# A change to a kernel

A Trainium2 kernel in raw Bass. Each change is traced through the code before it is run; then its result is given, and at the end why.

## The inputs

From the reference program:

~~~python
D_MODEL = 1024
BATCH = 1
SEQ = 1024
DEPTH = 1
DEC_BATCH = 8
DEC_SEQ = 1
PAST_LEN = 4096
PAGE_SIZE = 128
R_HEADS = 8
R_HEAD = 64
D_R = R_HEADS * R_HEAD
W_LORA = 64
A_LORA = 64
D_SHIFT = 3 * D_R + W_LORA + A_LORA
RWKV_SPLITS = (D_R, 2 * D_R, 3 * D_R, 3 * D_R + W_LORA)
RWKV_GN_EPS = 64e-5
N_HEADS = 8
N_KV = 2
HEAD_DIM = 64
D_N = N_HEADS * HEAD_DIM
D_KV = N_KV * HEAD_DIM
CMP_LEN = 32
CMP_STRIDE = 16
CMP_RATIO = CMP_LEN // CMP_STRIDE
SEL_BLOCK = 64
SEL_RATIO = SEL_BLOCK // CMP_STRIDE
N_SELECT = 16
WINDOW = 512
Q_BLOCK = 128
N_BRANCH = 3
P_DIM = 256
NORM_EPS = 1e-6
IN_SIZES = (D_SHIFT, D_R, D_N, D_KV, D_KV, D_KV, D_KV, D_KV, D_KV, N_BRANCH * N_HEADS, D_N, 2 * D_MODEL)
IN_SPLITS = tuple(int(c) for c in np.cumsum(IN_SIZES)[:-1])
D_IN = sum(IN_SIZES)
kernel_name = 'hybrid_rwkv7_nsa_decode_step'
~~~

The reference program's inputs, by name, type and shape:

~~~text
x_prompt: float32 [1, 1024, 1024]
x_sample: float32 [8, 1, 1024]
cache_k_cmp: float32 [1, 320, 128, 2, 64]
cache_v_cmp: float32 [1, 320, 128, 2, 64]
cache_k_sel: float32 [1, 320, 128, 2, 64]
cache_v_sel: float32 [1, 320, 128, 2, 64]
cache_k_win: float32 [1, 8, 512, 2, 64]
cache_v_win: float32 [1, 8, 512, 2, 64]
state_wkv: float32 [1, 8, 8, 64, 64]
state_shift: float32 [1, 8, 1664]
page_table: int32 [8, 32]
p_prompt: float32 [1, 1, 1024, 256]
p_sample: float32 [1, 8, 1, 256]
norm_g: float32 [1, 1024]
w_in: float32 [1, 1024, 6040]
rwkv_mu: float32 [1, 1664]
rwkv_w0: float32 [1, 512]
rwkv_wB: float32 [1, 64, 512]
rwkv_a0: float32 [1, 512]
rwkv_aB: float32 [1, 64, 512]
rwkv_k_k: float32 [1, 512]
rwkv_k_a: float32 [1, 512]
rwkv_r_k: float32 [1, 8, 64]
rwkv_ln_w: float32 [1, 512]
rwkv_ln_b: float32 [1, 512]
cmp_w1: float32 [1, 2, 2, 16, 64, 64]
cmp_b1: float32 [1, 2, 64]
cmp_w2: float32 [1, 2, 64, 64]
proj_r: float32 [1, 512, 1024]
proj_n: float32 [1, 512, 1024]
w_out: float32 [1, 1024, 1024]
w_pe: float32 [1, 256, 1024]
pe_norm_g: float32 [1, 1024]
w_pg: float32 [1, 1024, 1024]
final_norm_g: float32 [1024]
~~~

## The kernel

This version passes the check below. Parts that the changes do not touch are left out, as marked.

~~~python
import itertools
from contextlib import ExitStack
import concourse.bass as bass
from concourse import mybir
F32 = mybir.dt.float32
I32 = mybir.dt.int32
ALU = mybir.AluOpType
ACT = mybir.ActivationFunctionType
AX = mybir.AxisListType
P = 128
D = 1024
KC = D // P
NP = 1024
NB = 8
NT = NP // P
# ... lines 16 to 23 left out
OFF_KV = OFF_Q + DR
KVW = 6 * 128 + 24
OFF_ZGN = OFF_KV + KVW
OFF_MGR = OFF_ZGN + DR
OFF_MGN = OFF_MGR + D
# ... lines 29 to 45 left out
class Stage(ExitStack):
# ... lines 47 to 49 left out
    def sem(self, name):
        self.sems.append(self.nc.alloc_semaphore(name))
# ... lines 52 to 66 left out
def bc(ap, axis, n):
    a = ap.unsqueeze(axis)
    shape = list(a.shape)
# ... lines 70 to 74 left out
def sample_step(nc, k, x, o, ctx):
    NR = NB * 8
    def sb(name, shape):
        return ctx.enter_context(nc.sbuf_tensor(name, shape, F32))
    HH = HD // 2
    state = sb("s_state", [2 * NR, 2, HH, HD])
    S, T = state[:, 0], state[:, 1]
# ... lines 82 to 198 left out
def project_tokens(nc, k, x, o):
# ... lines 200 to 202 left out
    with Stage(nc) as ctx:
        def sb(name, shape):
            return ctx.enter_context(nc.sbuf_tensor(name, shape, F32))
# ... lines 206 to 214 left out
        first, hid = (small[0:HD, n * 4 * NCMP:(n + 1) * 4 * NCMP].rearrange("p (a g c) -> p a g c", a=2, g=2) for n in range(2))
# ... lines 216 to 221 left out
        paged, pt_ps, ix_ps, rt_ps, gated, rest = (ctx.sem(n) for n in (
# ... lines 223 to 240 left out
        def _(sp):
            def weights(dst, kh, h, sem):
                for c in range(0, 4, 2):
                    r = (4 * kh + c) * P
                    lo = OFF_KV + h * half
                    sp.dma_start(dst[:, c:c + 2, :], x.w_in[0, r:r + 2 * P, lo:lo + half].rearrange("(c p) n -> p c n", p=P)
# ... lines 247 to 289 left out
        def _(pe):
            def turn_rows(t):
# ... lines 292 to 303 left out
                for n, (tile, slot) in enumerate([(i, 0), (i, 1)] if kind == "cmp" else
# ... lines 305 to 374 left out
            pe.wait_ge(rest, 2)
# ... lines 376 to 378 left out
            for j in range(16):
                if j == CW1_SPLIT:
                    pe.wait_ge(in_cwb, 16 * 8)
                for kv in range(2):
                    for g in range(2):
                        h = slice(g * HD, (g + 1) * HD)
                        part, at = (w1[0], j) if j < CW1_SPLIT else (w1[1], j - CW1_SPLIT)
                        for u in range(2):
                            last = nc.tensor.matmul(k.ps[u * HD:(u + 1) * HD, g, kv * nch:(kv + 1) * nch], part[h, kv, at, u, :],
# ... lines 388 to 398 left out
            for g in range(2):
                h = slice(g * HD, (g + 1) * HD)
                nc.tensor.matmul(k.ps[h, 2, 0:NCMP], w2[:, 0, :], hid[:, 0, g, :], start=True, stop=True)
                last = nc.tensor.matmul(k.ps[0:NCMP, 3, g * HD:(g + 1) * HD], hid[:, 1, g, :], w2[:, 1, :],
# ... lines 403 to 406 left out
        def _(act):
# ... lines 408 to 444 left out
            for kv in range(2):
                nc.scalar.activation(first[:, kv, :, :], k.ps[0:HD, 0:2, kv * nch:kv * nch + NCMP], ACT.Identity,
# ... lines 447 to 450 left out
            nc.scalar.activation(k.kcT[:], k.ps[:, 2, 0:NCMP], ACT.Copy).then_inc(od, 1)
            nc.scalar.activation(k.vc[:], k.ps[0:NCMP, 3, 0:P], ACT.Copy).then_inc(od, 1)
        @block.vector
        def _(dve):
# ... lines 455 to 460 left out
            nc.vector.tensor_tensor(k.q_s[:], k.qT[:, :, NP:TT], bc(k.tab["q_unscale"][:], 2, NB), ALU.mult).then_inc(rest, 1)
# ... lines 462 to 493 left out
            last.then_inc(rest, 1)
# ... lines 495 to 500 left out
            for kv in range(2):
                nc.vector.tensor_tensor(hid[:, kv, :, :], k.ps[HD:P, 0:2, kv * nch + 1:(kv + 1) * nch],
                                        first[:, kv, :, :], ALU.add).then_inc(hd_, 1)
            dve.wait_ge(rt_ps, 1)
            nc.vector.tensor_copy(k.rowT_s[:], k.ps[:, 4, 0:4 * NB].rearrange("p (a b) -> p a b", b=NB)).then_inc(rest, 1)
            one.join(dve)
            dve.wait_ge(gated, 2)
            nc.vector.tensor_scalar(k.gates[:, 0, 0:8], k.gates[:, 0, 0:8], k.tab["seen"][:, 0:1], None, ALU.mult).then_inc(rest, 1)
# ... lines 509 to 555 left out
def project_input(nc, k, x, o):
# ... lines 557 to 560 left out
    with Stage(nc) as ctx:
        def sb(name, shape):
            return ctx.enter_context(nc.sbuf_tensor(name, shape, F32))
# ... lines 564 to 599 left out
        def load_vec(queue, row):
            col, src = row
            n, width = src.shape
            queue.dma_start(rows[col:col + n, 0:width], src).then_inc(in_vec, 16)
# ... lines 604 to 650 left out
        def _(pool):
# ... lines 652 to 660 left out
            for n, t in enumerate(Z_TILES[:-1]):
# ... lines 662 to 778 left out
        def _(act):
# ... lines 780 to 808 left out
            for u, (n, g) in enumerate(order):
# ... lines 810 to 814 left out
            for p in range(Z_PAIRS):
# ... lines 816 to 823 left out
                for j, t in enumerate((a, b)):
# ... lines 825 to 944 left out
NU = 2 * NPAIR
# ... lines 946 to 959 left out
def load_side(sp, w, sems, w_rows, i):
    at = 0
    for first, width in side_columns(i // 3)[i % 3]:
        sp.dma_start(w[:, i % 2, :, at:at + width], w_rows[:, :, first:first + width]).then_inc(sems[i % 2], 16)
        at += width
def side_landed(i):
    return 16 * sum(len(side_columns(n // 3)[n % 3]) for n in range(i % 2, i + 1, 2))
def side_at(m, slot):
# ... lines 968 to 970 left out
    if m == 0:
        return early + sum(SIDE_FIRST[:slot])
    before = early + sum(SIDE_FIRST) + (m - 1) * sum(SIDE_SLOTS)
    n = before + sum((SIDE_LAST if m == NU else SIDE_SLOTS)[:slot])
    return SIDE_TOTAL if m == NU and slot == len(SIDE_LAST) else n
def rwkv_prompt(nc, k, x, o):
    with Stage(nc) as ctx:
        w, s = Named(), Named()
        def sb(name, shape):
            return ctx.enter_context(nc.sbuf_tensor(name, shape, F32))
# ... lines 981 to 1061 left out
        def _(pe):
# ... lines 1063 to 1084 left out
            def lora(m):
# ... lines 1086 to 1090 left out
                for f in range(2):
                    for e, (bank, sem) in enumerate(((b0, s.lw), (b1, s.la))):
# ... lines 1093 to 1185 left out
            for m in range(NU):
                z, first, after = m % 2, m % 2 * 8, m + 1 < NU
# ... lines 1188 to 1209 left out
                for hq, he, q, e, cp, c in chunks():
                    if q:
                        for n, h in enumerate((he, half(1 - e))):
# ... lines 1213 to 1318 left out
                for cp in range(4):
                    for n, (lhs, rhs) in enumerate(((w.B[:], w.WQ[:, :, :, 1, :]), (w.K[:], w.V[:]))):
# ... lines 1321 to 1331 left out
                for cp in range(4):
                    for n, (lhs, rhs) in enumerate(((w.WQ[:, :, :, 1, :], w.Gbr[:]), (w.V[:], w.Gkr[:]))):
# ... lines 1334 to 1340 left out
                for c in range(8):
                    pe.wait_ge(s.s_out, 8 * m + m // 2 + 1 + c)
                    for q in range(2):
                        last = nc.tensor.matmul(k.ps[half(q), 0, c * HD:(c + 1) * HD], w.MT[half(q), c % 2, c // 2, :],
                                                w.SC[half(q), first + c, :], start=True, stop=True)
# ... lines 1346 to 1350 left out
                for c in range(8):
                    for q in range(2):
                        last = nc.tensor.matmul(k.ps[half(q), 2 + c % 2, c // 2 * HD:(c // 2 + 1) * HD],
                                                w.SC[half(q), first + c, :], w.Rs[half(q), c % 2, c // 2, :],
# ... lines 1355 to 1584 left out
        def _(dve):
# ... lines 1586 to 1706 left out
            for m in range(NU):
# ... lines 1708 to 1758 left out
                        side_odd(2 * m + 1)
                    if n < 4:
                        dve.wait_ge(s.x, 4 * m + n + 1)
                        nc.vector.tensor_copy(w.X[:].rearrange("p (q c) n -> p q (c n)", q=2), k.ps[:, 4:6, 0:256]
                                              ).then_inc(s.x_out, 1)
                    if n == 2 and m:
                        o_recip(m - 1)
                    if n == 4 and after:
                        k_normed(m + 1)
                dve.wait_ge(s.wq, m + 1)
                nc.vector.tensor_copy(w.WQ[:, 1].rearrange("p c a n -> p (c a n)"), k.ps[:, 3, :]).then_inc(s.wq_out, 1)
                if after:
                    a_decayed(m + 1)
                    b_grown(m + 1)
                if m == 0:
                    dve.wait_ge(s.s_bon, 1)
                    nc.vector.tensor_tensor(k.bon_s[:], k.ps[:, 4, 0:NPAIR * NB].rearrange("p (a b) -> p a b", b=NB), z_s[:, 8:12, :],
                                            ALU.mult).then_inc(s.s_dve, 1)
                dve.wait_ge(s.mn, m + 1)
                dve.wait_ge(s.endsd, m + 1)
                def evens(lo):
                    return k.ps[:, 0:2, lo:lo + 256].rearrange("p e (c n) -> p e c n", n=HD)
                nc.vector.tensor_tensor(w.MT, evens(0), over(k.tab["ident2"][:], 2, 4), ALU.add).then_inc(s.mnr_out, 1)
                nc.vector.tensor_tensor(w.Ns, evens(256), bc(w.ends[:, z, :].rearrange("p (c e) -> p e c", e=2), 3, HD),
                                        ALU.mult).then_inc(s.mnr_out, 1)
                if m == 0:
                    side_odd(1)
                dve.wait_ge(s.mnr_out, 3 * m + 2)
                for c in range(8):
                    dve.wait_ge(s.step, 8 * m + c + 1)
                    nc.vector.scalar_tensor_tensor(out=w.SC[:, z * 8 + c + 1, :], in0=k.ps[:, 0, c * HD:(c + 1) * HD],
                                                   scalar=w.ends[:, z, c:c + 1], in1=w.Ns[:, c % 2, c // 2, :], op0=ALU.mult,
                                                   op1=ALU.add).then_inc(s.s_out, 1)
                    if c == 0:
                        dve.wait_ge(s.mnr, m + 1)
                        nc.vector.tensor_tensor(w.Rs, k.ps[:, 2:4, 256:512].rearrange("p e (c n) -> p e c n", n=HD),
                                                w.RA[:, z, 0, :, :].rearrange("p (c e) n -> p e c n", e=2),
                                                ALU.add).then_inc(s.mnr_out, 1)
                    if c == 1 and m:
                        o_scaled(m - 1)
                    if c == 2 and after:
                        bonus(m + 1)
                    if c == 4 and m:
                        o_gated(m - 1)
                side_odd(2 * m + 2)
                if m + 2 < NU:
                    scan(m + 2)
                if z:
                    dve.wait_ge(s.st, m // 2 + 1)
                    nc.vector.tensor_copy(k.wkv[:, m - 1:m + 1, :], k.ps[0:HD, 1, 0:P].rearrange("p (q n) -> p q n", n=HD)
                                          ).then_inc(s.st_out, 1)
                if m + 2 < NU:
                    k_scale(m + 2)
            centre(NU - 1)
            var_eps(NU - 1)
            o_recip(NU - 1)
            o_normed(NU - 1)
            o_scaled(NU - 1)
            o_gated(NU - 1)
            side_last()
CW1_SPLIT = 7
def cmp_w1_views(k, pattern, **sizes):
    return [part[:].rearrange(pattern, j=n, u=2, e=HD, **sizes) for part, n in zip(k.cw1, (CW1_SPLIT, 16 - CW1_SPLIT))]
def load_cmp_weights(sp, x, w1, lo, hi, sem):
    n = 0
    for half in range(2):
        for kv in range(2):
            for u in range(2):
                sp.dma_start(w1[half * HD:(half + 1) * HD, kv, :, u, :],
                             x.cmp_w1[0, kv, u, lo:hi].rearrange("j d e -> d j e")).then_inc(sem, 16)
                n += 1
    return n
NCMP = NP // 16 - 1
W_SEL, W_WIN, W_CMP = NP, 640, 120
AT_RING, AT_LEAD, AT_GROUP, AT_SLOTS = 6912, 4, 4, 5
AT_ORDER = ((0, 4, 7, 1, 6, 2, 5, 3), (7, 0, 6, 4, 5, 1, 3, 2))
AT_SHORT_FIRST = (4, 5, 6)
AT_SPARE, AT_INPUT = AT_RING + 2 * NP, AT_RING + 2 * NP + KC * TT
AT_FIRST_INPUT, AT_LAST_INPUT = 4, 26
class PromptPlan:
# ... lines 1839 to 1854 stand in the diff
                    if sum(q[3] for q in s) + part[3] <= 512:
                        s.append(part)
                        break
# ... lines 1858 to 1864 stand in the diff
            for br in (1, 2, 0):
                self.pieces += [(w, br, t) for t in range(self.tiles(2 * w, br))]
                self.last_of[w, br] = len(self.pieces) - 1
            self.last_piece.append(len(self.pieces) - 1)
        self.events, queue, waiting = [], [], []
        ready = 0
        for s in range(0, len(self.steps), 2):
            for t in range(s, min(s + 2, len(self.steps))):
                self.events.append(("S", t))
            queue, waiting, ready = self.turns(s + 1, queue, waiting, ready)
        while ready < self.N // 2 or queue or waiting:
            self.events.append(("R", len(self.events)))
            queue, waiting, ready = self.turns(len(self.steps) + AT_LEAD, queue, waiting, ready)
        where = {e: p for p, e in enumerate(self.events)}
        self.place, self.freed, taken, self.last_input = {}, {}, [], 0
        for n in range(self.N):
            for br in self.by_need(n):
                first = where["S", self.first_step(n, br)]
                last = self.last_of[n // 2, br]
                for g in range(2):
                    w = self.width(n, br)
                    held = [q for q in taken if where["T", q[2]] >= first]
                    at = min(self.room(n, w, held), key=lambda a: (self.newest(a, w, taken), a))
                    over = [q[2] for q in taken if q[0] < at + w and at < q[1]]
                    self.place[n, br, g] = at
                    self.freed[n, br, g] = max(over) if over else None
                    taken = [q for q in taken if not (q[0] < at + w and at < q[1])] + [(at, at + w, last)]
                    if at >= AT_SPARE:
                        self.last_input = max(self.last_input, last)
    def room(self, n, w, held):
        zones = [(0, AT_RING), (AT_RING, AT_SPARE)]
        if AT_FIRST_INPUT <= n < AT_LAST_INPUT:
            zones.append((AT_SPARE, AT_INPUT))
        found = []
        for lo, hi in zones:
            for at in [lo] + [q[1] for q in held if lo <= q[0] < hi]:
                if at + w <= hi and not any(q[0] < at + w and at < q[1] for q in held):
                    found.append(at)
        return found
    def newest(self, at, w, taken):
        return max((q[2] for q in taken if q[0] < at + w and at < q[1]), default=-1)
    def turns(self, s, queue, waiting, ready):
        while ready < self.N // 2 and self.last_step[2 * ready + 1] + AT_LEAD <= s:
            queue = queue + list(range(self.first_of[ready], self.last_piece[ready] + 1))
            ready += 1
        now = queue[:AT_GROUP + (len(queue) > 8)]
        for a in range(0, max(len(waiting), len(now)), 2):
            self.events += [("V", pc) for pc in waiting[a:a + 2]] + [("T", pc) for pc in now[a:a + 2]]
        return queue[len(now):], now, ready
    def first_step(self, n, br):
        return min(s for s, parts in enumerate(self.steps) for q in parts if q[:2] == (n, br))
    def by_need(self, n):
        return sorted((1, 2, 0), key=lambda br: self.first_step(n, br))
    @staticmethod
    def head(n):
        return 2 * (n // (2 * NT)) + n % 2
    @staticmethod
    def tile(n):
        return AT_ORDER[n // (2 * NT)][n // 2 % NT]
    @staticmethod
    def tiles(n, br):
        i = PromptPlan.tile(n)
        return (1, i + 1, min(i, 4) + 1)[br]
    def width(self, n, br):
        return NCMP if br == 0 else self.tiles(n, br) * P
    @staticmethod
    def first_tile(n, br):
        return max(0, PromptPlan.tile(n) - 4) if br == 2 else 0
def store_tokens(sp, k, x, o):
    flat = "a t g d -> (a t) (g d)"
    for n, dst in enumerate((o.pk_cmp, o.pv_cmp, o.pk_sel, o.pv_sel, o.pk_win, o.pv_win)):
        lo = 0 if n < 4 else NT // 2
        k.stores(sp.dma_start(dst[0].rearrange(flat).rearrange("(i p) c -> p i c", p=P),
                     k.kvtok[:, lo:NT, n * P:(n + 1) * P]))
    for n, dst in enumerate((o.sk_cmp, o.sv_cmp, o.sk_sel, o.sv_sel)):
        k.stores(sp.dma_start(dst[0].rearrange(flat), k.kvtok[0:NB, NT, n * P:(n + 1) * P]))
    for n, (dst, old) in enumerate(((o.sk_win, x.cache_k_win), (o.sv_win, x.cache_v_win))):
        k.stores(sp.dma_start(dst[0, :, 0:511].rearrange("b t g d -> b (t g d)"),
                     old[0, :, 1:512].rearrange("b t g d -> b (t g d)")))
        k.stores(sp.dma_start(dst[0, :, 511].rearrange("b g d -> b (g d)"),
                     k.kvtok[0:NB, NT, (4 + n) * P:(5 + n) * P]))
EARLY_CHUNKS = 28
def gather_chunk(pool, k, x, unit, m, dst, sem):
    cache = (x.cache_k_cmp, x.cache_v_cmp)[unit // 4]
    rows = cache[0].rearrange("n (q j) g d -> (n q) (j g d)", j=16)
    b, hf = 2 * (unit % 4) + m // 2, m % 2
    pool.indirect_dma_start(out=dst.rearrange("p q b -> p (q b)"), out_offset=None, in_=rows,
                            in_offset=bass.IndirectOffsetOnAxis(ap=k.chunk_idx[:, hf, b:b + 1], axis=0)).then_inc(sem, 16)
def early_chunk(k, m):
    return k.xnT[:].rearrange("p a t -> p (a t)")[:, 2 * m * D:2 * (m + 1) * D].rearrange("p (q b) -> p q b", b=32)
def attend_prompt(nc, k, x, o):
    plan = PromptPlan()
    NPT = AT_SLOTS
    with Stage(nc) as ctx:
        def sb(name, shape):
            return ctx.enter_context(nc.sbuf_tensor(name, shape, F32))
        probs = sb("probs", [P, AT_RING])
        zones = ((0, probs), (AT_RING, k.kT[:, 0:2, :].rearrange("p a n -> p (a n)")),
                 (AT_SPARE, k.xnT[:].rearrange("p a t -> p (a t)")))
        pt = sb("probsT", [P, NPT, 512])
        first_m, neg_m, ls = (sb(n, [P, 6 * plan.N]) for n in ("first_min", "neg_max", "row_sums"))
        scored, masked, expd, capped, coef, scaled, pt_ps, pt_a, pt_v, pvd, gatedo = (ctx.sem(n) for n in (
            "scored", "masked", "exped", "capped", "coef", "scaled", "pt_ps", "pt_by_act", "pt_by_dve", "pv_done",
            "o_gated"))
        xn_out, in_w1, v_rows = ctx.sem("xnT_stored"), ctx.sem("in_block_w1"), ctx.sem("cmp_w1v_rows")
        block = ctx.enter_context(nc.Block())
        masked_at, count = {}, 0
        masked_step = []
        for parts in plan.steps:
            for n, br, lo, w, first, final in parts:
                for g in range(2):
                    count += 1
                    masked_at[n, br, lo, g] = count
            masked_step.append(count)
        def region(n, br, g, lo, w):
            at = plan.place[n, br, g]
            start, mem = [zone for zone in zones if zone[0] <= at][-1]
            return mem[:, at - start + lo:at - start + lo + w]
        def half(g):
            return slice(g * HD, (g + 1) * HD)
        def column(n, br, g):
            return 6 * n + 2 * br + g
        @block.sync
        def _(sp):
            sp.dma_start(k.xn_dram, k.xnT[:]).then_inc(xn_out, 16)
            w1 = cmp_w1_views(k, "p (j d u e) -> p j d u e", d=2)
            assert load_block_weights(sp, x, w1[0], 0, 0, CW1_SPLIT, in_w1) == BLOCK_DMAS
            assert load_block_weights(sp, x, w1[1], 0, CW1_SPLIT, 16, in_w1) == BLOCK_DMAS
            store_tokens(sp, k, x, o)
            for dh in range(2):
                for u in range(2):
                    sp.dma_start(k.w1v_dram[:, :, dh, u, :], x.cmp_w1[0, 1, u, :, 32 * dh:32 * dh + 32, :].rearrange("j d e -> d j e")
                                 ).then_inc(v_rows, 16)
            k.stores.wait(sp)
            sp.wait_ge(v_rows, 64)
            sp.wait_ge(xn_out, 16)
            sp.wait_ge(in_w1, 2 * 16 * BLOCK_DMAS)
        @block.tensor
        def _(pe):
            def score(s):
                if s >= 2:
                    pe.wait_ge(masked, masked_step[s - 2])
                at = 0
                for n, br, lo, w, first, final in plan.steps[s]:
                    j, i = plan.head(n), plan.tile(n)
                    keys = k.kcT if br == 0 else k.kT[:, 1 + br, :]
                    t0 = plan.first_tile(n, br) * P + lo
                    for g in range(2):
                        last = nc.tensor.matmul(k.ps[:, 2 * (s % 2) + g, at:at + w], k.qT[half(g), j, i * P:(i + 1) * P],
                                                keys[half(g), t0:t0 + w], start=True, stop=True)
                    at += w
                last.then_inc(scored, 1)
            def turn(pc):
                w, br, t = plan.pieces[pc]
                m = NCMP if br == 0 else P
                pe.wait_ge(scaled, 6 * (2 * w + 1) + 2 * (3, 1, 2)[br])
                if pc >= 2:
                    pe.wait_ge(pt_v if pc % 2 else pt_a, (pc - 2) // 2 + 1)
                for g in range(2):
                    for jj in range(2):
                        last = nc.tensor.transpose(k.ps[0:m, 4 + pc % 2, (2 * g + jj) * P:(2 * g + jj + 1) * P],
                                                   region(2 * w + jj, br, g, t * P, m), k.ident[:])
                last.then_inc(pt_ps, 1)
            def values(pc):
                w, br, t = plan.pieces[pc]
                m = NCMP if br == 0 else P
                if pc == plan.first_of[w] and w >= 2:
                    pe.wait_ge(gatedo, w - 1)
                pe.wait_ge(pt_v if pc % 2 else pt_a, pc // 2 + 1)
                for g in range(2):
                    at = (1 + 2 * br) * P + g * HD
                    vals = k.vc[:, half(g)] if br == 0 else k.kvtok[:, plan.first_tile(2 * w, br) + t, at:at + HD]
                    last = nc.tensor.matmul(k.ps[half(g), 6 + w % 2, 0:2 * P], vals, pt[0:m, pc % NPT, 2 * g * P:2 * (g + 1) * P],
                                            start=(br == 1 and t == 0), stop=(br == 0))
                last.then_inc(pvd, 1)
            for kind, u in plan.events:
                if kind == "S":
                    score(u)
                elif kind == "T":
                    turn(u)
                elif kind == "V":
                    values(u)
            keep_clock(nc, k, 0, 8)
        def copied(pc):
            m = NCMP if plan.pieces[pc][1] == 0 else P
            return pt[0:m, pc % NPT, :], k.ps[0:m, 4 + pc % 2, :]
        @block.scalar
        def _(act):
            def exps(s):
                for n, br, lo, w, first, final in plan.steps[s]:
                    for g in range(2):
                        if final:
                            at, every = column(n, br, g), region(n, br, g, 0, plan.width(n, br))
                            act.wait_ge(masked, masked_at[n, br, lo, g])
                            nc.scalar.activation(every, every, ACT.Exp, scale=-1.0, bias=neg_m[:, at:at + 1],
                                                 accum_out=ls[:, at:at + 1]).then_inc(expd, 1)
            held = []
            for kind, u in plan.events:
                if kind == "S":
                    if u % 2 == 0:
                        for s in held:
                            exps(s)
                        held = []
                    held = held + [u]
                elif kind == "T" and u % 2 == 0:
                    to, src = copied(u)
                    act.wait_ge(pt_ps, u + 1)
                    if u >= NPT:
                        act.wait_ge(pvd, u - NPT + 1)
                    nc.scalar.activation(to, src, ACT.Copy).then_inc(pt_a, 1)
                elif kind == "R":
                    for s in held:
                        exps(s)
                    held = []
        @block.vector
        def _(dve):
            exped = [0]
            def mask(s):
                dve.wait_ge(scored, s + 1)
                at = 0
                for n, br, lo, w, first, final in plan.steps[s]:
                    j, i = plan.head(n), plan.tile(n)
                    nt = plan.tiles(n, br)
                    base = (W_WIN + 8 * (NT - 1 - i), W_SEL - P * (i + 1), P * (5 - nt))[br] + lo
                    dist = k.dist_sel if br == 1 else k.dist_near
                    for g in range(2):
                        c = column(n, br, g)
                        if not first:
                            dve.wait_ge(masked, masked_at[n, br, 512 - lo, g])
                        elif plan.freed[n, br, g] is not None:
                            dve.wait_ge(pt_ps, plan.freed[n, br, g] + 1)
                        if first and plan.place[n, br, g] >= AT_SPARE:
                            dve.wait_ge(xn_out, 16)
                        to = neg_m if final else first_m
                        nc.vector.tensor_tensor_reduce(out=region(n, br, g, lo, w), in0=k.ps[:, 2 * (s % 2) + g, at:at + w],
                                                       in1=dist[:, base:base + w], scale=2.0 ** -(4 * g + j + 1),
                                                       scalar=3e38 if first else first_m[:, c:c + 1], op0=ALU.add, op1=ALU.min,
                                                       accum_out=to[:, c:c + 1]).then_inc(masked, 1)
                    at += w
            def coefs(n):
                dve.wait_ge(expd, 6 * (n + 1))
                nc.vector.tensor_scalar(ls[:, 6 * n:6 * n + 6], ls[:, 6 * n:6 * n + 6], 1e-30, None, ALU.max).then_inc(capped, 1)
                dve.wait_ge(capped, n + 1)
                nc.vector.reciprocal(ls[:, 6 * n:6 * n + 6], ls[:, 6 * n:6 * n + 6]).then_inc(coef, 1)
            def gate(w):
                j, i = plan.head(2 * w), plan.tile(2 * w)
                dve.wait_ge(pvd, plan.last_piece[w] + 1)
                dst = k.zgn[:, j:j + 2, i * P:(i + 1) * P]
                nc.vector.tensor_tensor(dst, k.ps[:, 6 + w % 2, 0:2 * P].rearrange("p (a n) -> p a n", a=2), dst, ALU.mult
                                        ).then_inc(gatedo, 1)
            done = 0
            for kind, u in plan.events:
                if kind == "S":
                    mask(u)
                    while done < plan.N and plan.last_step[done] + 2 <= u:
                        coefs(done)
                        done += 1
                elif kind == "T" and u % 2 == 1:
                    to, src = copied(u)
                    dve.wait_ge(pt_ps, u + 1)
                    if u >= NPT:
                        dve.wait_ge(pvd, u - NPT + 1)
                    nc.vector.tensor_copy(to, src).then_inc(pt_v, 1)
                elif kind == "V":
                    w = plan.pieces[u][0]
                    if u == plan.last_piece[w]:
                        gate(w)
                elif kind == "R":
                    while done < plan.N:
                        coefs(done)
                        done += 1
        @block.gpsimd
        def _(pool):
            for n in range(plan.N):
                j, i = plan.head(n), plan.tile(n)
                if n == EARLY_CHUNKS:
                    pool.wait_ge(xn_out, 16)
                    pool.wait_ge(pt_ps, plan.last_input + 1)
                    for m in range(4):
                        gather_chunk(pool, k, x, 0, m, early_chunk(k, m), k.in_c0[m])
                pool.wait_ge(coef, n + 1)
                for br in (1, 2, 0):
                    for g in range(2):
                        at, gate = column(n, br, g), 8 * br + 4 * g + j
                        every = region(n, br, g, 0, plan.width(n, br))
                        nc.gpsimd.tensor_scalar(every, every, ls[:, at:at + 1], k.gates[:, i, gate:gate + 1], ALU.mult,
                                                ALU.mult).then_inc(scaled, 1)
CHUNK_TABLES = ("cmp_bias",)
LATER_TABLES = ("dup8", "slot_no", "block_pos", "slot_of", "own_row", "win_bias", "unit_of")
NPAGE = 32
PAST = 4096
NSLOT = 15
NROW = NSLOT * 8
VRING = 4
NQ = NB * 8
def load_block_weights(sp, x, w1, kv, lo, hi, sem):
    n = 0
    for i in range(4):
        for dh in range(2):
            for u in range(2):
                sp.dma_start(w1[32 * i:32 * i + 32, :, dh, u, :],
                             x.cmp_w1[0, kv, u, lo:hi, 32 * dh:32 * dh + 32, :].rearrange("j d e -> d j e")).then_inc(sem, 16)
                n += 1
    return n
BLOCK_DMAS = 16
def compress_sample(nc, k, x):
    ring, units = 4, [(kv, q) for kv in range(2) for q in range(NB // 2)]
    with Stage(nc) as ctx:
        def sb(name, shape, dt=F32):
            return ctx.enter_context(nc.sbuf_tensor(name, shape, dt))
        w1k, w1v = cmp_w1_views(k, "p (j d u e) -> p j d u e", d=2), sb("cmp_w1v", [P, 16, 2, 2, HD])
        w2 = k.cw2
        chunks = sb("chunks", [P, ring - 1, 64, 32])
        spare = k.zT[:, 8:13, :].rearrange("p a t -> p (a t)")[:, NB * 2 * P:NB * 2 * P + 2 * D]
        raw = [chunks[:, n] for n in range(ring - 1)] + [spare.rearrange("p (q b) -> p q b", b=32)]
        turned2 = sb("chunksT", [P, 2, 16, 2, 4, 32])
        xn_flat = k.xnT[:].rearrange("p a t -> p (a t)")
        ct = [turned2[:], xn_flat[:, 0:8 * D].rearrange("p (d j g m b) -> p d j g m b", d=2, j=16, g=2, b=32)]
        first, hid = sb("s_first", [HD, 1 + 4 * 256]), sb("s_hid", [HD, 1 + 4 * 256])
        kcT = sb("s_kcT", [P, 2, 256])
        in_tab, in_later, in_w, in_xn = (ctx.sem(n) for n in ("in_tab", "in_later_tabs", "in_cmp_w1v", "in_xnT"))
        in_c = [ctx.sem(f"in_chunks{n}") for n in range(ring)]
        zeroed, qz, tr, conv, fd, hd, sd, w2p, w2o, scd, sco = (ctx.sem(n) for n in (
            "sc_zeroed", "q_spread", "c_turned",
            "c_conv", "c_first", "c_hidden", "c_silu", "c_w2", "c_w2_out", "c_scored", "c_scores_out"))
        block = ctx.enter_context(nc.Block())
        NU = len(units)
# ... lines 2192 to 2197 left out
        def _(sp):
# ... lines 2199 to 2210 left out
            for part in range(4):
                sp.wait_ge(parted, part + 1)
                at = slice(2 * part * D, 2 * (part + 1) * D if part < 3 else KC * TT)
# ... lines 2214 to 2217 left out
        def _(pool):
            nc.gpsimd.memset(first[:, 0:1], 0.0).then_inc(zeroed, 1)
# ... lines 2220 to 2226 left out
        def _(pe):
            def convolve(v, part):
                kv, s, dh = units[v][0], v % 2, part // 2
                for j in range(8 * (part % 2), 8 * (part % 2) + 8):
                    for i in range(4):
                        h = slice(32 * i, 32 * i + 32)
                        part, at = (w1v, j) if kv else (w1k[0], j) if j < CW1_SPLIT else (w1k[1], j - CW1_SPLIT)
                        last = nc.tensor.matmul(k.ps[:, 4 * s + i, 0:256], part[h, at, dh, :, :].rearrange("p u e -> p (u e)"),
# ... lines 2235 to 2300 left out
        def _(act):
# ... lines 2302 to 2312 left out
            for v in range(NU):
# ... lines 2314 to 2322 left out
                nc.scalar.activation(by_block(first[:, 1:1025]), conv_out(slice(0, HD), v % 2), ACT.Identity,
# ... lines 2324 to 2328 left out
        def _(dve):
# ... lines 2330 to 2350 left out
            def hidden(v):
# ... lines 2352 to 2358 left out
                nc.vector.tensor_tensor(by_block(hid[:, 0:1024]), conv_out(slice(HD, P), v % 2), by_block(first[:, 0:1024]),
# ... lines 2360 to 2380 left out
class MergeGates:
# ... lines 2382 to 2386 left out
    def load(self, sp, n):
        if n >= 2:
            sp.wait_ge(self.summed, 3 * (n - 1))
        lo = OFF_MGR + n * P
        sp.dma_start(self.w[:, n % 2], self.rows[:, :, lo:lo + P]).then_inc(self.in_w[n % 2], 16)
# ... lines 2392 to 2413 left out
FILL_END = 3 * KC * KC - 3 * FILL_SOFT - NB * FILL_WINDOW - FILL_SELECT - FILL_INDEX - 2 * FILL_SPREAD - 4 * (sum(FILL_KEYS) + FILL_SCORE + 2 * FILL_TURN)
CQ = TT // 4
# ... lines 2416 to 2419 left out
def load_merge_pair(sp, k, x, u):
    s, p = u % 2, u % 4
    for j in range(2):
        f = p + 4 * j
        if u < GATE_UNITS:
            lo = OFF_MGN + f * P
            sp.dma_start(k.wq[:, s, j], x.w_in[0].rearrange("(c p) n -> p c n", p=P)[:, :, lo:lo + P]).then_inc(k.in_merge_w[s], 16)
# ... lines 2427 to 2432 left out
def merge_landed(u):
    return sum(32 if n < GATE_UNITS else 96 for n in range(u % 2, u + 1, 2))
def attend_sample(nc, k, x):
    NBG, NBLK, HB = 2 * NB, 64, 32
    with Stage(nc) as ctx:
        def sb(name, shape):
            return ctx.enter_context(nc.sbuf_tensor(name, shape, F32))
# ... lines 2440 to 2476 left out
        ktr, kta, ktv, scd, lowd, expd, ptr_, pta, ptv, pvd = (ctx.sem(n) for n in (
# ... lines 2478 to 2507 left out
        def _(pool):
# ... lines 2509 to 2519 left out
            for q in range(4):
                for t, n in enumerate(VALUE_UNITS[q]):
# ... lines 2522 to 2528 left out
                for t, n in enumerate(VALUE_UNITS[q]):
                    gather(ring_v[q % 2][:, t, :], v_rows, n, in_v[q])
        @block.tensor
        def _(pe):
# ... lines 2533 to 2612 left out
            for q in range(4):
# ... lines 2614 to 2629 left out
                if q:
                    pe.wait_ge(expd, q)
                else:
                    pe.wait_ge(distd, 1)
                for a in range(2):
# ... lines 2635 to 2638 left out
                    for t, n in enumerate(VALUE_UNITS[q]):
# ... lines 2640 to 2643 left out
                pe.wait_ge(expd, q + 1)
# ... lines 2645 to 2671 left out
        def _(act):
# ... lines 2673 to 2684 left out
            for q in range(4):
# ... lines 2686 to 2694 left out
                nc.scalar.activation(prob[:].rearrange("p r n -> p (r n)"), k.ps[:, 2:4, :].rearrange("p a n -> p (a n)"), ACT.Exp,
                                     scale=-1.0, bias=least[:, q:q + 1], accum_out=sums[:, q:q + 1]).then_inc(expd, 1)
# ... lines 2697 to 2704 left out
        def _(dve):
# ... lines 2706 to 2735 left out
            for a in range(2):
                part = slice(32 * a, 32 * a + 32)
                one, other = bc(imp[:, part], 2, NBLK), bc(imp[:], 1, 32)
                order(nc.vector.tensor_tensor(gt, other, one, ALU.is_gt))
                order(nc.vector.tensor_tensor(eq, other, one, ALU.is_equal))
                order(nc.vector.tensor_tensor(eq, eq, tie[:, part, :], ALU.mult))
                order(nc.vector.tensor_tensor(gt, gt, eq, ALU.add))
                order(nc.vector.tensor_reduce(rank[:, part], gt, AX.X, ALU.add))
# ... lines 2744 to 2797 left out
            dve.wait_ge(expd, 4)
# ... lines 2799 to 2812 left out
def merge_branches(nc, k, x):
    with Stage(nc) as ctx:
# ... lines 2815 to 2918 left out
        def _(act):
            for r in range(MERGE_ROUNDS):
                u, n = unit_of(r)
                for b, bank in enumerate((bank_a(r, 0), 6, bank_a(r, 0))):
# ... lines 2923 to 2929 left out
                if r < GATE_UNITS:
                    for b, (j, h) in enumerate(((0, 0), (1, 1), (0, 1), (1, 0))):
# ... lines 2932 to 2940 left out
        def _(dve):
# ... lines 2942 to 2967 left out
            def finished(r, b):
                u, n = unit_of(r)
                j, h = ((0, 0), (1, 1), (0, 1), (1, 0))[b]
                for i in range(2):
                    dve.wait_ge(summed, 14 * r + (7, 9, 11, 13)[b] + i)
                    f, q = u % 4 + 4 * j, held[:, min(b, 2), i, :]
                    part = k.ps[:, (4 + i, bank_a(r, i), 6 + i, bank_a(r, i))[b], 0:CQ]
                    gate = k.mT[:, f, columns(i, h)] if n == 0 else gate_block(f, i, h)
                    if b < 3:
                        dve.wait_ge(copied, 6 * r + (1, 3, 5)[b] + i)
                        to = q if r >= GATE_UNITS else gate_block(f, i, h)
                        nc.vector.tensor_tensor(to, part, q, ALU.add).then_inc(added, 1)
                        part = q
                        if r >= GATE_UNITS:
                            dve.wait_ge(added, 6 * r + 2 * b + i + 1)
                    if r >= GATE_UNITS:
                        if n == 1 and u == GATE_UNITS and b == 0 and i == 0:
                            dve.wait_ge(sigd, 8 * GATE_UNITS)
                        nc.vector.tensor_tensor(gate, part, gate, ALU.mult).then_inc(gated, 1)
# ... lines 2987 to 3012 left out
        def _(pool):
            for r in range(GATE_UNITS + 1, MERGE_ROUNDS, 2):
                u, n = unit_of(r)
                for b, (j, h) in enumerate(((0, 0), (1, 1), (0, 1), (1, 0))):
# ... lines 3017 to 3021 left out
def finish_tokens(nc, k, x, o):
    Q, LO, NPR = D // 4, NP - 24, NT // 2
    BA, BB, BCC = (0, 1), 2, 3
    with Stage(nc) as ctx:
        def sb(name, shape):
            return ctx.enter_context(nc.sbuf_tensor(name, shape, F32))
# ... lines 3028 to 3060 left out
        def part(j, half, p):
# ... lines 3062 to 3065 left out
        def factors(name, u):
# ... lines 3067 to 3069 left out
            return {"P1": (part(0, 0, p), w[:, 0:4, cols(0)], a, True),
                    "P5": (sums[:, s, 0], wot[:, 0], BCC, True),
                    "P6": (sums[:, s, 1], wot[:, 1], a, False),
                    "P2": (part(0, 1, p), w[:, 4:8, cols(0)], BB, True),
                    "P7": (sums[:, s, 2], w[:, 0:4, cols(1)], a, False),
                    "P3": (sums[:, s, 3], w[:, 4:8, cols(1)], BCC, False),
                    "P4": (part(1, 1, p), wot[:, 2], a, False)}[name]
# ... lines 3077 to 3110 left out
        def _(pe):
            def product(name, u):
                left, right, bank, first = factors(name, u)
                for c in range(4):
                    last = nc.tensor.matmul(k.ps[:, bank, :], left[:, c, :], right[:, c, :], start=(first and c == 0),
# ... lines 3116 to 3276 left out
        def _(act):
# ... lines 3278 to 3304 left out
            def square_y(p, j, half, ready, count):
                v, first = 2 * p + j, half == 1
                act.wait_ge(ready, count)
                nc.scalar.activation(sg[:, p % 2, j, cols(half)], h[:, v, cols(half)], ACT.Square,
                                     accum_out=ms[:, 1 if first else 2, v:v + 1]).then_inc(y_sq, 1)
                if first:
# ... lines 3311 to 3362 left out
        def _(pool):
# ... lines 3364 to 3373 left out
            for p in range(NPR - 1):
                for n, half in enumerate((1, 0)):
# ... lines 3376 to 3382 left out
        def _(dve):
            def operand_sums(u):
# ... lines 3385 to 3391 left out
                nc.vector.tensor_tensor(to[0], part(1, 0, p), part(1, 1, p), ALU.add).then_inc(s_made, 1)
                nc.vector.tensor_tensor(to[2], part(0, 0, p), part(1, 0, p), ALU.subtract)
                dve.wait_ge(s_made, 4 * u + 1)
                nc.vector.tensor_tensor(to[1], to[0], part(0, 0, p), ALU.subtract).then_inc(s_made, 2)
                dve.wait_ge(s_made, 4 * u + 3)
                nc.vector.tensor_tensor(to[3], part(0, 1, p), to[1], ALU.subtract).then_inc(s_made, 1)
            def residual(p, group, j, half, bank, first):
                dve.wait_ge(h_ps, 7 * p + group)
                if first:
# ... lines 3401 to 3521 left out
def hybrid_trunk(nc, tables, ins, outs):
# ... lines 3523 to 3531 left out
    with ExitStack() as ctx:
        k = Named()
        k.tab = {}
        def sb(name, shape, dt=F32):
            return ctx.enter_context(nc.sbuf_tensor(name, shape, dt))
# ... lines 3537 to 3553 left out
        def sb(name, shape):
            return early.enter_context(nc.sbuf_tensor(name, shape, F32))
# ... lines 3556 to 3565 left out
        with ExitStack() as rw:
            for n in RW_TABLES:
                k.tab[n] = rw.enter_context(nc.sbuf_tensor(n, list(x.tab[n].shape), F32))
# ... lines 3569 to 3573 left out
            k.cw1 = [cmp_w.enter_context(nc.sbuf_tensor("cmp_w1a", [P, CW1_SPLIT * 4 * HD], F32, side="right"))]
# ... lines 3575 to 3582 left out
        k.cw1.append(cmp_w.enter_context(nc.sbuf_tensor("cmp_w1b", [P, (16 - CW1_SPLIT) * 4 * HD], F32, side="right")))
        k.cw2 = cmp_w.enter_context(nc.sbuf_tensor("cmp_w2", [HD, 2, HD], F32, side="right"))
        with ExitStack() as pr:
            def psb(name, shape):
                return pr.enter_context(nc.sbuf_tensor(name, shape, F32))
            k.kvtok = psb("kvtok", [P, NT + 1, KVW])
            k.tab["page_of"] = psb("page_of", list(x.tab["page_of"].shape))
            k.dist_sel, k.dist_near = zT[:, 12, 0:W_SEL], psb("dist_near", [P, W_WIN + W_CMP])
            k.kT = psb("kT", [P, 4, NP])
            k.kcT = psb("kcT", [P, NCMP])
            k.vc = psb("vc", [NCMP, P])
# ... lines 3594 to 3596 left out
        with ExitStack() as sa:
            def ssb(name, shape, dt=F32):
                return sa.enter_context(nc.sbuf_tensor(name, shape, dt))
            for n in CHUNK_TABLES + LATER_TABLES:
                k.tab[n] = ssb(n, list(x.tab[n].shape))
# ... lines 3602 to 3631 left out
def kernel(**inputs):
# ... lines 3633 to 3638 left out
    for name in _INS:
        a = _np.ascontiguousarray(inputs[name])
        arrays[f"in_{name}_dram"] = a
        ins.append(nc.dram_tensor(f"in_{name}_dram", a.shape, _mybir.dt.from_np(a.dtype), kind="ExternalInput").ap())
    for name, shape in _OUTS:
        outs.append(nc.dram_tensor(f"out_{name}_dram", shape, F32, kind="ExternalOutput").ap())
# ... lines 3645 to 3650 left out
~~~

## The check

Each version is built for the chip and then run in the instruction-level simulator with its race detector on. The run must end, and the outputs must be finite and agree with the reference within bounds. A version can fail by a data race, a semaphore race, a deadlock, NaN or inf, wrong values, a read of memory that it has not written, or a refusal by the build. The simulator fills memory that was never written with NaN and refuses most reads of bytes that still belong to an earlier tile.

## Change 1, to the kernel above

~~~diff
--- before.py
+++ after.py
@@ -1839,16 +1839,17 @@
     def __init__(self):
         self.N = 4 * NT
         self.steps, self.last_step = [], []
-        for n in range(self.N):
-            i = self.tile(n)
+        for pair in range(self.N // 2):
+            i = self.tile(2 * pair)
             full, rest = [], []
-            for br, w in ((1, self.width(n, 1)), (2, self.width(n, 2)), (0, NCMP)):
-                cuts = list(range(0, w, 512))
-                short_first = i in AT_SHORT_FIRST and len(cuts) == 2
-                for lo in cuts:
-                    width = min(512, w - lo)
-                    first, final = (width < 512, width == 512) if short_first else (lo == 0, lo + 512 >= w)
-                    (full if width == 512 else rest).append((n, br, lo, width, first, final))
+            for n in (2 * pair, 2 * pair + 1):
+                for br, w in ((1, self.width(n, 1)), (2, self.width(n, 2)), (0, NCMP)):
+                    cuts = list(range(0, w, 512))
+                    short_first = i in AT_SHORT_FIRST and len(cuts) == 2
+                    for lo in cuts:
+                        width = min(512, w - lo)
+                        first, final = (width < 512, width == 512) if short_first else (lo == 0, lo + 512 >= w)
+                        (full if width == 512 else rest).append((n, br, lo, width, first, final))
             packed = []
             for part in rest:
                 for s in packed:
@@ -1858,7 +1859,7 @@
                 else:
                     packed.append([part])
             self.steps += packed + [[part] for part in full] if i in AT_SHORT_FIRST else [[part] for part in full] + packed
-            self.last_step.append(len(self.steps) - 1)
+            self.last_step += [max(s for s, parts in enumerate(self.steps) for q in parts if q[0] == n) for n in (2 * pair, 2 * pair + 1)]
         self.pieces, self.last_piece, self.first_of, self.last_of = [], [], [], {}
         for w in range(self.N // 2):
             self.first_of.append(len(self.pieces))
~~~

### Trace

1. The diff in order.
 - Hunk 1, `PromptPlan.__init__`: the loop goes from one `n` to pairs (2p, 2p+1). `full` and `rest` collect the parts of both, so one packed step (one PSUM bank per g, at most 512 columns) may hold parts of two n. The order of `self.steps` changes.
 - Hunk 2: `last_step` gets two entries per pair, each the latest step that holds a part of that n.
 - Reached through the plan: `steps`, `masked_at`, `masked_step`, `events`, `place`, `freed`; semaphores `scored`, `masked`, `expd`, `coef`, `scaled`; buffers `probs`, `ls`, `first_m`, `neg_m`, banks 0 to 3.

2. The new steps by hand, pair 0. `AT_ORDER[0][0]` = 0, so tile 0: widths 128, 128 and NCMP = 1024//16 - 1 = 63. `rest` in order: (0,br1,128), (0,br2,128), (0,br0,63), (1,br1,128), (1,br2,128), (1,br0,63). First fit under 512: 128+128+63+128 = 447; the next 128 gives 575 and opens a second list; the last 63 returns to the first, 510. Step 0 holds all of n=0 plus (1,br1) and (1,br0); step 1 holds (1,br2). `last_step` = [0, 1].

3. Pair 1. `AT_ORDER[0][1]` = 4, in `AT_SHORT_FIRST`; br1 and br2 are 640 wide, cuts 0 and 512. The part at lo=512 is 128 wide, `first` True and `final` False; the part at lo=0 is 512 wide, `final` True. The short parts pack into step 2: (2,br1), (2,br2), (2,br0), (3,br1), (3,br0), 510 columns; step 3: (3,br2). Then full steps: 4 = (2,br1), 5 = (2,br2), 6 = (3,br1), 7 = (3,br2). `last_step[2]` = 5 and `last_step[3]` = 7.

4. PE and PSUM. Does a mixed step overrun a bank or reuse one early? `at` advances per part and ends at most 510. `score(s)` waits `masked >= masked_step[s - 2]`, the running count over whole steps, and `scored` rises once per step. Mask offsets follow the same `at`. These remain matched.

5. Does the running minimum survive? `mask` for a part with `first` False waits `masked_at[n, br, 512 - lo, g]`. For (2,br1,lo=0) the key is lo=512, issued in step 2. For a long-first tile the key of lo=512 is lo=0, issued in a full step, ahead of packed. The keys exist and come earlier, so this wait is sound for both orders.

6. Is the exponential's order still what its consumer counts? ACT walks each step's parts and issues `nc.scalar.activation(every, every, ACT.Exp, ... accum_out=ls[:, at:at + 1]).then_inc(expd, 1)` only for `final` parts, both g. DVE in `coefs(n)` does `dve.wait_ge(expd, 6 * (n + 1))` and then reads and writes `ls[:, 6 * n:6 * n + 6]`. The threshold means "all six of n" only when the first 6(n+1) exponentials belong to 0..n.
 - Pair 0: step 0 gives six for n=0 mixed with n=1, yet the list order puts n=0's three parts first, so increments 1 to 6 are n=0. Increments 7 to 12 are n=1. `coefs(0)` and `coefs(1)` are right.
 - Pair 1: step 2 finals are (2,br0) and (3,br0), increments 13 to 16. Step 3 has none. Step 4, (2,br1), gives 17 and 18. Step 5, (2,br2), gives 19 and 20. Step 6 gives 21, 22 and step 7 gives 23, 24.
 - `coefs(2)` waits for 18. That is met after (2,br1), with (2,br2) still outstanding. Its two columns are 6*2+2*2+g = 16 and 17, inside the slice 12:18 that DVE caps and inverts.

7. Could another wait close this? `coefs(2)` is issued after `mask(u)` with u >= `last_step[2] + 2` = 7. `mask(7)` waits `scored >= 8`; `score(7)` waits `masked` of step 5, a DVE count. None of them includes an ACT completion for step 5. The `pt_ps` waits in DVE's T events and in `freed` lead to pieces of pair 0, since pair 1 is queued only from `last_step[3] + AT_LEAD` = 11; those rest on `scaled` for n <= 1. `pvd` likewise concerns pair 0. So no edge joins the exponential of (2,br2) to the DVE access of columns 16 and 17. ACT and DVE are independent engines; the Trainium skill's overview page says they synchronize only through semaphores. The access stays unordered however the clocks fall.

8. The same hole downstream. `coefs(2)` raises `coef` to 3; Pool then passes `pool.wait_ge(coef, n + 1)` and its `tensor_scalar(every, every, ...)` rewrites the (2,br2) region, which ACT's exponential also reads and writes in place. That pair has no edge either. If ACT were late enough, DVE would read a column never written.

9. Deadlock? Waits on `expd` are met no later than n's own last exponential, and at n odd the count 6(n+1) covers the whole pair. `PromptPlan.turns` queues a pair after the odd member's last step plus 4; here 7 is past 5. No cycle appears in the traced part.

10. Space in the score ring. `room` could return an empty list, and `min` would then fail at build. Pair 0 takes 4*319 = 1276 and pair 1 takes 4*1343 = 5372, together 6648 of 8960. Pair 2 (tile 7) takes 4*1727 = 6908 but may use the input zone from n=4. The last pairs take 2300, 4348 and 3324. First steps within a pair are no longer monotone while `taken` drops partly covered entries, which could also lose a `freed` wait. The full placement was not run by hand; no overflow is shown.

11. Forecast. The fault met first is at `coefs(2)`: increments of n=3 fill the count for n=2, leaving ACT's writes of `ls` columns 16 and 17 and DVE's access unordered, present on every schedule. Stale or NaN values depend on ACT being late. A placement failure at build remains a smaller possibility. The race detector is expected to report a data race.

Verdict before the run: it fails with a data race (chance of passing: 4 in 100).

### Result

The version failed with a data race.

~~~text
RaceCondition: Single-core race (core 0)
READ(row_sums) without proper synchronization with prior op WRITE(row_sums) which is Activation instruction #411, but this READ is only synchronized with Activation instructions through #410.
Prior Instruction I-11862 : ACT Activation wait:S[masked]>=27 out=[dt.float32@probs_set+2556:[[6912, 128], [1, 640]], dt.float32@row_sums_set+16:[[192, 128], [1, 1]]] in=[dt.float32@probs_set+2556:[[6912, 128], [1, 640]], dt.float32@neg_max_set+16:[[192, 128], [1, 1]], -1, 0] func=ActivationFunctionType.Exp  update:S[exped]++1
Current Instruction I-12485 : DVE TensorScalarPtr wait:S[exped]>=18 out=[dt.float32@row_sums_set+12:[[192, 128], [1, 6]]] in=[dt.float32@row_sums_set+12:[[192, 128], [1, 6]], 0.000000000000000000000000000001] op0=AluOpType.max reverse0=False op1=AluOpType.bypass reverse1=False apply_transpose=False is_tensor_scalar_addr=False is_scalar_tensor_tensor=False is_tensor_tensor_scan=False negate_second_output=False  update:S[capped]++1
~~~

## Trying a fix

Step 6 found it: Activation #411, `S[masked]>=27`, writes `row_sums` column 16, (2,br2); the DVE read waits `exped>=18`, reaching #410. The wait needs n=2's own final count, 20. Step 10's partly covered entries in `taken` assume the same order by n and are kept too.

~~~diff
--- before.py
+++ after.py
@@ -1879,4 +1879,5 @@
         where = {e: p for p, e in enumerate(self.events)}
         self.place, self.freed, taken, self.last_input = {}, {}, [], 0
+        gone = []
         for n in range(self.N):
             for br in self.by_need(n):
@@ -1885,7 +1886,8 @@
                 for g in range(2):
                     w = self.width(n, br)
-                    held = [q for q in taken if where["T", q[2]] >= first]
+                    held = [q for q in taken + gone if where["T", q[2]] >= first]
                     at = min(self.room(n, w, held), key=lambda a: (self.newest(a, w, taken), a))
-                    over = [q[2] for q in taken if q[0] < at + w and at < q[1]]
+                    over = [q[2] for q in taken + gone if q[0] < at + w and at < q[1]]
+                    gone += [q for q in taken if q[0] < at + w and at < q[1]]
                     self.place[n, br, g] = at
                     self.freed[n, br, g] = max(over) if over else None
@@ -1972,4 +1974,5 @@
         masked_at, count = {}, 0
         masked_step = []
+        exped_at, finals = {}, 0
         for parts in plan.steps:
             for n, br, lo, w, first, final in parts:
@@ -1977,4 +1980,7 @@
                     count += 1
                     masked_at[n, br, lo, g] = count
+                    if final:
+                        finals += 1
+                        exped_at[n] = finals
             masked_step.append(count)
         def region(n, br, g, lo, w):
@@ -2104,5 +2110,5 @@
                     at += w
             def coefs(n):
-                dve.wait_ge(expd, 6 * (n + 1))
+                dve.wait_ge(expd, exped_at[n])
                 nc.vector.tensor_scalar(ls[:, 6 * n:6 * n + 6], ls[:, 6 * n:6 * n + 6], 1e-30, None, ALU.max).then_inc(capped, 1)
                 dve.wait_ge(capped, n + 1)
~~~

`exped_at` follows ACT's step order, so each `coefs(n)` waits for its own six exponentials. ACT issues them no later than the event where DVE waits, so no cycle follows. Keeping displaced entries in `gone` restores their liveness and `freed` waits when first steps run backwards within a pair. The main risk is that `room` then finds no space and the build fails; the full placement is not worked out by hand. Chance of passing: 80 in 100.

The patched version passed the check.

The run confirms that the `row_sums` race is gone and that `room` still finds space; nothing was run on a chip. The `exped_at` lines cure the fault and keep the pair packing. Where they raise the count, as from 18 to 20 for n=2, the exponentials of n itself need it. The `gone` lines were not run alone, so neither their need nor their effect is proven; they may add `freed` waits.

## Why change 1 failed

A threshold on a shared counter stands for one item's work only if the increments up to it, in issue order, include all of that item's. ACT issues the exponentials in the order of `plan.steps`. The old loop put every part of one n into the steps before any part of the next, and that alone made 6(n+1) exact. The pair loop took this away.

A chip is exposed too: the Trainium skill's overview page has the engines synchronize only through semaphores, so DVE may take a stale sum and Pool may scale a region ACT is still rewriting. On a chip. Not run; timing may hide it.

The trace in hindsight. Step 6 decided it, by recounting the exponentials of pair 1. Step 7 rightly found no other edge into `coefs(2)`.

Step 10 left a placement failure and a lost `freed` wait open, without a full run of the placement. The patched version builds and passes, so its placement fits, with displaced entries kept in `gone`. The runs do not show whether a `freed` wait was really lost before, since the failing run stopped at the `row_sums` race.

Step 8's second race, Pool's `tensor_scalar` against the same exponential, hangs on the same early count. It is closed in the patched version, where `coef` reaches 3 only after increment 20. Step 9's finding of no cycle fits a run that passed with the longer wait.

To carry over. When a change interleaves work items that share one counting semaphore, re-enumerate the increments in the new issue order and check each threshold of the form "k per item" against the last producer of that item.
